# A change to a kernel

A Trainium2 kernel in raw Bass. Each change is traced through the code before it is run; then its result is given, and at the end why.

## The inputs

From the reference program:

~~~python
D_MODEL = 1024
BATCH = 1
SEQ = 512
DEPTH = 2
HEAD_DIM = 64
N_HEADS = D_MODEL // HEAD_DIM
SB_HEADS = N_HEADS // 2
NSA_HEADS = N_HEADS - SB_HEADS
NSA_KV_GROUPS = 2
FOX_HEADS = N_HEADS
CMP_LEN = 32
CMP_STRIDE = 16
SEL_LEN = 64
SEL_TOP = 16
WINDOW = 512
N_BRANCH = 3
Q_BLOCK = 128
ROPE_THETA = 500000.0
ROT_DIM = HEAD_DIM // 4
D_FF = 256 * ((8 * D_MODEL // 3 + 255) // 256)
CONV_WIDTH = 3
NORM_EPS = 1e-6
N_EVEN = (DEPTH + 1) // 2
N_ODD = DEPTH // 2
SB_W = SB_HEADS * HEAD_DIM
NSA_QW = NSA_HEADS * HEAD_DIM
NSA_KVW = NSA_KV_GROUPS * HEAD_DIM
EVEN_SPLITS = (SB_W, SB_W, SB_W, NSA_QW) + (NSA_KVW,) * 6 + (NSA_HEADS * N_BRANCH,)
EVEN_IN = sum(EVEN_SPLITS)
FOX_W = FOX_HEADS * HEAD_DIM
ODD_SPLITS = (FOX_W, FOX_W, FOX_W, FOX_HEADS)
ODD_IN = sum(ODD_SPLITS)
N_ATT_HEADS = 8
ATT_W = N_ATT_HEADS * HEAD_DIM
N_IDX_HEADS = 4
IDX_DIM = HEAD_DIM
INDEX_TOPK_MAX = 256
D_SSM = D_MODEL
SSM_HEAD_DIM = 64
N_SSM_HEADS = D_SSM // SSM_HEAD_DIM
N_GROUPS = 2
def setup_inputs(seed=0):
    out = dict(first_inputs(seed))
    for name, value in second_inputs(seed + 1).items():
        if name != "x":
            out[name + "_2"] = value
    return out
def setup_inputs(seed=0):
    import zlib
    import numpy as np
    out = dict(_drawn_inputs(seed))
    spreads = {}
    factors = {'attn_norm': 3.016,
     'ev_cmp_pos_k': 8.0,
     'ffn_conv_b': 3.983,
     'final_norm': 2.742,
     'b_ada_2': 2.801,
     'norm_g_2': 3.016,
     'conv_b_2': 8.0,
     'd_skip_2': 3.855,
     'ssm_norm_g_2': 4.88}
    for name, (base, spread) in spreads.items():
        noise = np.random.default_rng([zlib.crc32(name.encode()), seed]).standard_normal(out[name].shape)
        drawn = base * np.exp(spread * noise) if base else spread * noise
        out[name] = jnp.asarray(drawn.astype(out[name].dtype))
    for name, factor in factors.items():
        out[name] = (out[name] * factor).astype(out[name].dtype)
    return out
~~~

## The kernel

This version passes the check below. Parts that the changes do not touch are left out, as marked.

~~~python
# ... lines 1 to 3 stand in the diff
from concourse import mybir
F32 = mybir.dt.float32
F32R = mybir.dt.float32r
BF16 = mybir.dt.bfloat16
ALU = mybir.AluOpType
ACT = mybir.ActivationFunctionType
AX = mybir.AxisListType
P = 128
D = 1024
KD = D // P
SEQ = 512
NT = SEQ // P
DH = 64
# ... lines 17 to 23 left out
NCMP = 31
CMP_LEN = 32
CMP_STRIDE = 16
TOPK = 128
RAW = 5
# ... lines 29 to 34 stand in the diff
    return [(layer, j // KD, j % KD) for j in range(first, first + (2 if n < 2 else 1))]
def stream():
    tiles = []
    def full(name, layer, cols):
        for k in range(KD):
            tiles.append((name, layer, k * P, cols))
    def proj(name, layer, start, width):
        for i in range(0, width, P):
            full(name, layer, list(range(start + i, start + min(i + P, width))))
    def tall(name, layer, kt, first=0):
# ... lines 45 to 56 left out
    sq, sk, sv, nq, kc, vc, ksl, vsl, kwn, vwn, g = 0, 512, 1024, 1536, 2048, 2176, 2304, 2432, 2560, 2688, 2816
# ... lines 58 to 76 left out
        for part in range(3):
# ... lines 78 to 103 left out
def vec_layout():
    at, n = {}, 0
# ... lines 106 to 114 left out
        at[name, layer] = n
# ... lines 116 to 132 left out
def constants():
# ... lines 134 to 147 left out
    def rope(rot, theta, pos):
        half = rot // 2
# ... lines 150 to 185 left out
    put(b, CB, "strictT", np.where(i[:, None] >= i[None, :], NEG, 0.0))
    put(b, CB, "cmp", np.repeat(np.where(seen, 0.0, NEG)[:, :, None, :], 4, axis=2))
    sn = np.zeros((96, 16), np.float32)
    for q in range(3):
# ... lines 190 to 195 stand in the diff
    def __getitem__(self, at):
        p, part, k, f = at
        return self.parts[part][p, k, f]
class Signal:
    def __init__(self, sem, known, final=False):
        self.sem, self.known, self.count, self.at = sem, known or {}, 0, {}
        self.final = final
    def mark(self, key=None, n=1):
        self.count += n
        assert key is None or key not in self.at, key
        self.at[key] = self.count
        return self.sem, n
# ... lines 208 to 227 stand in the diff
def build(nc, ins, out, known=None, final=False):
    stream_of, x_in, vec_in, cf_in, cb_in, rot_in = ins
    tiles = stream()
    kinds = ["PE" if t[0].startswith("ev_cmp") else "DVE" if t[0] == "w_ada_2" else "split" for t in tiles[::KD]]
    place = np.cumsum([k == "split" for k in kinds]) - 1
    splits = [p for p, k in enumerate(kinds) if k == "split"]
    ada_panel = dict(zip([st for l in range(2) for n in range(FC) for st in ada_steps(l, n)],
                         [p for p, k in enumerate(kinds) if k == "DVE"]))
    n_tiles = stream_of.shape[0] * KD
    with ExitStack() as ctx:
        def sb(name, shape, dt=F32):
            return ctx.enter_context(nc.sbuf_tensor(name, shape, dt))
# ... lines 240 to 252 left out
        arena_r = nc.alloc_sbuf_tensor_at("arena_r", [P, ARENA], F32R, offset=arena_at)
        psum = [ctx.enter_context(nc.psum_tensor(f"bank{i}", [P, SEQ], F32)) for i in range(NBANK)]
        mean_bank = ctx.enter_context(nc.psum_tensor("mean_bank", [P, SEQ], F32))
# ... lines 256 to 263 stand in the diff
        const_landed = ctx.enter_context(nc.semaphore("const_landed"))
        out_stored = ctx.enter_context(nc.semaphore("out_stored"))
        def cst(name):
            o, w = CF[name]
            return cf[:, o:o + w]
        def cstb(name):
            o, w = CB[name]
            return cb[:, o:o + w]
# ... lines 272 to 274 left out
        class Area:
            def __init__(self, base=0):
                self.at = base
            def take(self, *shape):
                n = int(np.prod(shape))
                a = arena[:, self.at:min(self.at + n, ARENA)]
                self.at += n
                assert self.at <= ARENA, self.at
                if len(shape) == 2:
                    a = a.rearrange("p (a b) -> p a b", a=shape[0])
                elif len(shape) == 3:
                    a = a.rearrange("p (a b c) -> p a b c", a=shape[0], b=shape[1])
                return a
            def take_r(self, *shape):
                at = self.at
                self.take(int(np.prod(shape)))
                a = arena_r[:, at:self.at]
                if len(shape) == 2:
                    return a.rearrange("p (a b) -> p a b", a=shape[0])
                return a.rearrange("p (a b c) -> p a b c", a=shape[0], b=shape[1])
            def take16(self, n):
                a = arena[:, self.at:self.at + n // 2].bitcast(BF16)
                self.at += n // 2
                return a
        ident = cst("ident")
        identb = cstb("ident")
        tile_no = [0]
        def mm(pe, *args, done=None, ends=None, **kw):
            i = pe.matmul(*args, **kw)
            if done is not None:
                i.then_inc(*filled.mark(done))
                if ends is not None:
                    filled.at["panel", ends] = filled.count
            elif ends is not None:
                i.then_inc(*filled.mark(("panel", ends)))
            return i
        def tp(pe, *args, done=None):
            i = pe.transpose(*args)
            if done is not None:
                i.then_inc(*filled.mark(done))
            return i
        def landed(eng, panel):
            eng.wait_ge(panel_landed[panel % RAW], 16 * (panel // RAW + 1))
# ... lines 318 to 330 left out
        def pe_linear(pe, key, n, rhs, rows, ready):
            bank = banks.take(pe, (key, n))
            for k in range(rows):
# ... lines 334 to 336 left out
                last = k == rows - 1
                mm(pe, bank[:, :], lhsT=hi, rhs=rhs[:, 0, k, :], start=(k == 0), stop=False)
                mm(pe, bank[:, :], lhsT=hi, rhs=rhs[:, 1, k, :], start=False, stop=False)
                mm(pe, bank[:, :], lhsT=lo, rhs=rhs[:, 0, k, :], start=False, stop=last,
                   done=(key, n) if last else None, ends=ends)
            banks.panel_of[key, n] = (tile_no[0] - 1) // KD
        def pe_turn(pe, key, n, src, width=P):
            pe.wait_ge(*act_made[key, "T", n])
            bank = banks.take(pe, (key, "nat", n))
            for t in range(NT):
                tp(pe, bank[:, t * width:(t + 1) * width], src[0:width, t * P:(t + 1) * P], ident[0:width, 0:width],
                   done=(key, "nat", n) if t == NT - 1 else None)
        def turned_bank(key, n, width=P):
# ... lines 350 to 385 left out
        def act_square(act, key, src, k, waits):
# ... lines 387 to 390 left out
            act.activation(hv[:, k % 4, :], src[:, k, :], ACT.Square).then_inc(*act_made.mark((key, "sq", k)))
        def pe_mean(pe, key, k):
            pe.wait_ge(*act_made[key, "sq", k])
            mm(pe, mean_bank[:, :], lhsT=cst("mean_d"), rhs=hv[:, k % 4, :], start=(k == 0), stop=(k == KD - 1),
               done=(key, "m", k))
        def dve_inverse(dve, key, r, bank, last):
            dve.wait_ge(*filled[last])
            dve.tensor_scalar(r, bank, EPS, None, ALU.add).then_inc(*dve_made.mark((key, "eps")))
# ... lines 399 to 403 left out
        def norm(key, gain, free=None, mod=None, to_x=False):
# ... lines 405 to 419 left out
            def dve_part(dve):
# ... lines 421 to 424 left out
                for k in range(KD + 1):
# ... lines 426 to 433 left out
                    if k and not to_x:
# ... lines 435 to 438 left out
                        else:
                            dve.wait_ge(*act_made[(key, j), "hi"])
                            dve.scalar_tensor_tensor(out=lo, in0=hv[:, j % 4, :], scalar=mod[1](j),
                                                     in1=hi.bitcast(F32), op0=ALU.add, op1=ALU.subtract)\
                               .then_inc(*dve_made.mark(((key, j), "lo")))
# ... lines 444 to 450 stand in the diff
                for w in ready:
                    pe.wait_ge(*w)
# ... lines 453 to 459 stand in the diff
                           done=None if extra else (key, "s", i))
                        for j, (a, b, c, w) in enumerate(extra):
                            for wt in w:
                                pe.wait_ge(*wt)
                            mm(pe, bank[:, c:c + b.shape[-1]], lhsT=a, rhs=b, start=False, stop=j == len(extra) - 1,
                               done=(key, "s", i) if j == len(extra) - 1 else None)
                    if 2 <= i < M + 2:
                        j = i - 2
# ... lines 468 to 474 stand in the diff
                    if i >= 3:
                        j = i - 3
# ... lines 477 to 488 stand in the diff
                        if i >= 3:
                            act.wait_ge(*filled[key, "t", i - 3])
# ... lines 491 to 497 stand in the diff
                        if j >= 3:
                            act.wait_ge(*filled[key, "o", j - 3])
# ... lines 500 to 505 stand in the diff
                        W = maps[i]["width"]
                        dve.wait_ge(*filled[key, "s", i])
                        if i >= 3:
                            dve.wait_ge(*act_made[key, "p", i - 3])
                        dve.tensor_reduce(mx(i), banks[key, "s", i][:, 0:W], AX.X, ALU.max, negate=True)\
                           .then_inc(*dve_made.mark((key, "max", i)))
                    if 1 <= i < M + 1:
                        j = i - 1
                        dve.wait_ge(*act_made[key, "p", j])
                        dve.reciprocal(sm(j), sm(j)).then_inc(*dve_made.mark((key, "inv", j)))
# ... lines 516 to 519 left out
                    if 2 <= i < M + 2 and not on_act[i - 2]:
# ... lines 521 to 527 left out
                        banks.drain((key, "t", j), "dve_made")
                    if i >= 3:
# ... lines 530 to 534 left out
                        if m["add"] is not None:
                            dve.wait_ge(*m["add"])
                            dve.scalar_tensor_tensor(out=m["out"], in0=o, scalar=sm(j), in1=m["out"], op0=ALU.mult,
                                                     op1=ALU.add).then_inc(*dve_made.mark((key, "out", j)))
                        else:
# ... lines 540 to 545 stand in the diff
                for w in waits:
                    pe.wait_ge(*w)
                for k in range(n):
                    bank = banks.take(pe, (key, k))
                    for t in range(NT):
                        tp(pe, bank[:, t * P:(t + 1) * P], src[:, t, k * P:(k + 1) * P], ident,
                           done=(key, k) if t == NT - 1 else None)
            def act_part(act):
                for w in free:
                    act.wait_ge(*w)
                for k in range(0, n, 2):
                    act.wait_ge(*filled[key, k])
                    act.activation(dst[:, k, :], banks[key, k][:, :], ACT.Copy).then_inc(*act_made.mark((key, k)))
                    banks.drain((key, k), "act_made")
            def dve_part(dve):
                for w in free:
                    dve.wait_ge(*w)
                for k in range(1, n, 2):
                    dve.wait_ge(*filled[key, k])
                    dve.tensor_copy(dst[:, k, :], banks[key, k][:, :]).then_inc(*dve_made.mark((key, k)))
                    banks.drain((key, k), "dve_made")
# ... lines 567 to 569 left out
        def turned_parts(key, src, dst, waits):
            def pe_part(pe):
                for w in waits:
                    pe.wait_ge(*w)
                for k in range(KD):
                    bank = banks.take(pe, (key, k))
                    for t in range(NT):
                        tp(pe, bank[:, t * P:(t + 1) * P], src[:, t, k * P:(k + 1) * P], ident,
                           done=(key, k) if t == NT - 1 else None)
# ... lines 579 to 582 left out
            def dve_part(dve):
                for k in range(KD):
                    dve_lo(dve, dst[:, 0, k, :], dst[:, 1, k, :], banks[key, k][:, :], (key, k))
                    banks.drain((key, k), "dve_made")
# ... lines 587 to 589 left out
        def project(items, ready, rtmp, vt, table=None):
# ... lines 591 to 613 left out
            def act_part(act):
                for i, it in enumerate(items):
# ... lines 616 to 618 left out
                    else:
# ... lines 620 to 622 left out
                        if kind == "turn":
                            j = turns.index(i)
                            if j >= 2:
                                prev = items[turns[j - 2]]
# ... lines 627 to 654 left out
        def item(key, n, kind, dst=None, **kw):
            return dict(key=key, n=n, kind=kind, dst=dst, **kw)
        def back_to_x(key, src, rows, ready, nxt, gate=None):
# ... lines 658 to 670 left out
        def dve_residual(dve, key, gate=None):
            for n in range(KD):
# ... lines 673 to 680 left out
                banks.drain((key, n), "dve_made")
# ... lines 682 to 689 left out
        def dve_conv_taps(dve, key, n, cv, ws):
# ... lines 691 to 699 left out
            banks.drain((key, n), "dve_made")
        def rope_parts(key, n, dst, table, width=SEQ):
# ... lines 702 to 707 left out
            def dve_part(dve, tmp):
                dve.wait_ge(*filled[key, "rot", n])
                dve.tensor_tensor(tmp, banks[key, "rot", n][:, 0:width], sin, ALU.mult)\
                   .then_inc(*dve_made.mark((key, "sin", n)))
                banks.drain((key, "rot", n), "dve_made")
                dve.tensor_tensor(dst, dst, cos, ALU.mult).then_inc(*dve_made.mark((key, "cos", n)))
                dve.wait_ge(*dve_made[key, "cos", n])
                dve.tensor_tensor(dst, dst, tmp, ALU.add).then_inc(*dve_made.mark((key, "roped", n)))
            return pe_part, dve_part
# ... lines 717 to 725 stand in the diff
        x_nat = A.take(NT, D)
        def pe_start(pe):
            pe.wait_ge(x_landed, 16)
            pe.wait_ge(const_landed, 48)
        def all_consts(eng):
            eng.wait_ge(const_landed, 48)
        then(pe=pe_start, act=all_consts, dve=all_consts, pool=all_consts)
        then(turned("x", x_nat, xT, KD, []))
        prog["pe"].append(lambda pe: [pe_mean(pe, "h0", k) for k in range(KD)])
        prog["act"].append(lambda act: [act_square(act, "h0", xT, k, [turned_at("x")(k)]) for k in range(KD)])
        prog["act"].append(lambda act: keep_up(act, "act", ("kvc", 0)))
        prog["dve"].append(lambda dve: keep_up(dve, "dve", ("kvc", 0)))
        then(norm("h0", ("attn_norm", 0)))
        A = Area()
        sq, sk = A.take(4, SEQ), A.take(4, SEQ)
# ... lines 741 to 758 stand in the diff
        items += [item("nq", n, "rope", nq[:, n, :], scale=SCALE) for n in range(4)]
        items += [item("vsw", n, "turn", vsw[:, n, :, :]) for n in range(2)]
        items += [item("gates", 0, "turn", gates, width=24, func=ACT.Sigmoid)]
        items += [item("sk", n, "copy", sk[:, n, :]) for n in range(4)]
        items += [item("sq", n, "copy", sq[:, n, :], scale=SCALE) for n in range(4)]
        items += [item("sv", n, "turn", sv[:, :, n * P:(n + 1) * P]) for n in range(4)]
        def dve_rot(dve):
            dve.wait_ge(rot_landed, 16)
        then(dve=dve_rot)
        then(project(items, h_at("h0"), rtmp, vt, ROPE8))
        def dve_kin(dve):
            for n, name in enumerate(("pos_k", "pos_v")):
                dve.wait_ge(*act_made["kvc", n])
                o = VEC[name, 0]
                pos = vec[:, o:o + CMP_LEN].rearrange("p (l c) -> p l c", c=1).to_broadcast([P, CMP_LEN, NCMP])
                for half in range(2):
                    ls = slice(half * CMP_STRIDE, (half + 1) * CMP_STRIDE)
                    first = half * CMP_STRIDE
                    src = kvc[:, n, first:first + NCMP * CMP_STRIDE].rearrange("p (c l) -> p l c", l=CMP_STRIDE)
                    dve.tensor_tensor(kin[:, n, ls, :], src, pos[:, ls, :], ALU.add)\
                       .then_inc(*dve_made.mark(("kin", n, half)))
        then(dve=dve_kin)
        rope_c = rope_parts("kcr", 0, kcr[:, 0:NCMP], ("perm8", cst("cosc"), cst("sinc")), NCMP)
        def pe_compress(pe):
            for n in range(2):
                for half in range(2):
                    pe.wait_ge(*dve_made["kin", n, half])
# ... lines 786 to 792 left out
        def act_compress(act):
# ... lines 794 to 796 left out
            banks.drain(("cmp", 0), "act_made")
            act.wait_ge(*filled["cmp", 1])
            act.activation(vcn[0:NCMP, :], banks["cmp", 1][0:NCMP, 0:P], ACT.Copy).then_inc(*act_made.mark("vcn"))
            banks.drain(("cmp", 1), "act_made")
        def dve_compress(dve):
            rope_c[1](dve, rtmp[:, 0, 0:NCMP])
        then(pe=pe_compress, act=act_compress, dve=dve_compress)
# ... lines 804 to 806 left out
        def pe_cmp(pe):
            pe.wait_ge(*dve_made["kcr", "roped", 0])
            pe.wait_ge(*dve_made["nq", "roped", 3])
            pe.wait_ge(*act_made["vcn"])
            for qt in range(NT):
# ... lines 812 to 819 left out
                for half in range(2):
                    bank = banks.take(pe, ("ct", qt, half))
                    for j in range(4):
                        h = 4 * half + j
                        tp(pe, bank[0:32, j * P:(j + 1) * P], cpx[:, 32 * h:32 * h + 32], ident,
                           done=("ct", qt, half) if j == 3 else None)
                bank = banks.take(pe, ("co", qt))
                for h in range(8):
# ... lines 828 to 830 left out
                    mm(pe, bank[:, h * DH:(h + 1) * DH], lhsT=cpt[0:NCMP, h // 4, (h % 4) * P:(h % 4 + 1) * P],
                       rhs=vcn[0:NCMP, g * DH:(g + 1) * DH], start=True, stop=True,
                       done=("co", qt) if h == 7 else None)
        def act_cmp(act):
            for qt in range(NT):
                act.wait_ge(*dve_made["csub", qt, 1])
                act.activation(cpx, cpx, ACT.Exp).then_inc(*act_made.mark(("cexp", qt)))
                for half in range(2):
                    act.wait_ge(*filled["ct", qt, half])
                    if qt:
                        act.wait_ge(*filled["co", qt - 1])
                    act.activation(cpt[0:32, half, :], banks["ct", qt, half][0:32, :], ACT.Copy)\
                       .then_inc(*act_made.mark(("cpt", qt, half)))
                    banks.drain(("ct", qt, half), "act_made")
        def dve_cmp(dve):
            for qt in range(NT):
                if qt:
                    dve.wait_ge(*filled["ct", qt - 1, 1])
                for g in range(2):
# ... lines 850 to 858 left out
                    banks.drain(("cs", qt, g), "dve_made")
# ... lines 860 to 862 left out
                dve.tensor_tensor(by_head(cpx), by_head(cpx), seen, ALU.mult).then_inc(*dve_made.mark(("c01", qt)))
                dve.wait_ge(*dve_made["c01", qt])
                dve.tensor_reduce(den, by_head(cpx), AX.X, ALU.add).then_inc(*dve_made.mark(("cden", qt)))
# ... lines 866 to 868 left out
                dve.tensor_tensor(den, den, dzero, ALU.add).then_inc(*dve_made.mark(("cd1", qt)))
# ... lines 870 to 872 left out
                if qt == 0:
                    dve.wait_ge(*act_made["gates", "turned", 0])
                dve.tensor_tensor(den, den, gates[:, qt, 0:24:3], ALU.mult).then_inc(*dve_made.mark(("cg", qt)))
                dve.wait_ge(*dve_made["cg", qt])
                dve.wait_ge(*filled["co", qt])
                dve.tensor_tensor(onat[:, qt, 512:1024].rearrange("p (h c) -> p h c", h=8),
                                  by_head(banks["co", qt][:, :]),
                                  den.rearrange("p (h c) -> p h c", c=1).to_broadcast([P, 8, DH]), ALU.mult)\
                   .then_inc(*dve_made.mark(("cout", qt)))
                banks.drain(("co", qt), "dve_made")
        then(pe=pe_cmp, act=act_cmp, dve=dve_cmp)
        def small_cols(base, i, n=3):
            return small[:, base + i % n:base + i % n + 1]
        maps = []
        for b in range(2):
            for h in range(8):
                g, c = divmod(h, 4)
                r = slice(DH * g, DH * g + DH)
                for qt in range(NT):
                    W = (qt + 1) * P
                    maps.append(dict(
                        q=nq[r, c, qt * P:W], k=ksw[r, b, 0:W], width=W,
                        masks=[(identb, cstb("causal"), qt * P, ())],
                        v=lambda t, b=b, g=g: vsw[:, b, t, g * DH:(g + 1) * DH],
# ... lines 897 to 986 stand in the diff
        then(back_to_x("mix0", oT, KD, lo_of("ot0"), "f0"))
        csil, mod, gsc = small[:, 64:72], small[:, 80:128], small[:, 128:144]
        prog["act"].insert(1, lambda act: act.activation(csil, vec[:, VEC["c", 0]:VEC["c", 0] + KD], ACT.Silu)
                           .then_inc(*act_made.mark("csil")))
        def ffn(layer, nxt, hfree, arena_free):
            key = f"f{layer}"
            then(norm(key, ("ffn_norm", layer), hfree))
            A = Area()
# ... lines 995 to 1020 left out
            def dve_mod(dve, l, b):
# ... lines 1022 to 1026 left out
                banks.drain(("mod", l, b), "dve_made")
# ... lines 1028 to 1036 left out
            def parts(first):
# ... lines 1038 to 1094 left out
        then(act=act_rot)
        then(norm("h1", ("attn_norm", 1), filled[("f0", "b"), FC - 1]))
        A = Area()
# ... lines 1098 to 1101 left out
        rest, rest2 = PT1[:, 0, :], PT1[:, 1, :]
# ... lines 1103 to 1139 left out
        items = [item("f", 0, "own", do=dve_f)]
# ... lines 1141 to 1143 left out
        then(act=lambda act: act.wait_ge(*filled[("f0", "y"), KD - 1]), dve=lambda dve: dve.wait_ge(*filled[("f0", "y"), KD - 1]))
        then(project(items, h_at("h1"), None, vt1))
        then(act=act_f, dve=dve_cum)
        maps = []
# ... lines 1148 to 1163 left out
        then(act=lambda act: [act_square(act, "L0h", xT, k, [dve_made["xn", "scaled", k]]) for k in range(KD)],
             pe=lambda pe: [pe_mean(pe, "L0h", k) for k in range(KD)])
        ROPE32 = ("perm32", rot[:, 0, :], rot[:, 1, :])
        def block2(l, nxt, hfree, arena_free):
# ... lines 1168 to 1188 left out
            onat = A.take(NT, 512)
            Pb = A.take(3, SEQ)
            rtmp = relu = Area(A.at).take(2, SEQ)
            PT = A.take(3, SEQ)
# ... lines 1193 to 1198 left out
            items = [item(K + "qi", n, "rope", qi[:, n, :]) for n in range(2)]
# ... lines 1200 to 1417 left out
            def dve_ssd(dve):
# ... lines 1419 to 1433 left out
                for g in range(2):
                    dve.wait_ge(*act_made[K + "cb", g])
                    c3 = cbt[:, g, :].rearrange("p (t w) -> p t w", t=NT)
                    tri = cst("causalT").rearrange("p (t w) -> p t w", t=1).to_broadcast([P, NT, P])
# ... lines 1438 to 1445 left out
                for t in range(NT - 1):
# ... lines 1447 to 1453 left out
                    for g in range(2):
# ... lines 1455 to 1459 left out
                        else:
                            dve.wait_ge(*act_made[K + "cd"])
                            dve.wait_ge(*dve_made[K + "st", t - 1, g])
                            prev = st[:, t - 1, g * 512:(g + 1) * 512].rearrange("p (h c) -> p h c", h=8)
# ... lines 1464 to 1507 left out
            at = A.at
# ... lines 1509 to 1559 left out
            def pe_gn(pe):
                for g in range(2):
                    bank = banks.take(pe, (K + "gn", "mean", g))
                    for j in range(4):
                        pe.wait_ge(*act_made[K + "gn", "sq", 4 * g + j])
                        mm(pe, bank[:, :], lhsT=cst("mean_g"), rhs=sq2[:, 4 * g + j, :], start=(j == 0), stop=(j == 3),
                           done=(K + "gn", "mean", g) if j == 3 else None)
# ... lines 1567 to 1607 left out
            def dve_merge(dve):
                for n in range(0, KD, 2):
                    for m in (n, n + 1):
                        keep_up(dve, "dve", (K + "ya", m))
                    for m in (n, n + 1):
                        keep_up(dve, "dve", (K + "gls", m))
                        for j, key in enumerate(("ya", "ys")):
# ... lines 1615 to 1618 left out
                            banks.drain((K + key, m), "dve_made")
                        dve.wait_ge(*pool_made[K + "mg", m])
                        dve_lo(dve, mg[:, 0, m, :], mg[:, 1, m, :], sg[:, m % 2, 0, :], (K + "mg", m))
            def pool_merge(pool):
                for n in range(KD):
                    for j in range(2):
                        pool.wait_ge(*dve_made[K + "tg", n, j])
                    pool.tensor_tensor(sg[:, n % 2, 0, :], sg[:, n % 2, 0, :], sg[:, n % 2, 1, :], ALU.add)\
                        .then_inc(*pool_made.mark((K + "mg", n)))
# ... lines 1628 to 1632 left out
        A = Area()
        y_nat = A.take(NT, D)
        def pe_back(pe):
            for k in range(KD):
                pe.wait_ge(*dve_made["fin", "scaled", k])
            for t in range(NT):
                for half in range(2):
                    bank = banks.take(pe, ("back", t, half))
                    for j in range(4):
                        tp(pe, bank[:, j * P:(j + 1) * P], xT[:, half * 4 + j, t * P:(t + 1) * P], ident,
                           done=("back", t, half) if j == 3 else None)
        def act_back(act):
            act.wait_ge(*filled["L1out", KD - 1])
            for t in range(NT):
# ... lines 1647 to 1649 left out
                banks.drain(("back", t, 0), "act_made")
# ... lines 1651 to 1654 left out
        def dve_back(dve):
            for t in range(NT):
# ... lines 1657 to 1659 left out
                banks.drain(("back", t, 1), "dve_made")
        then(pe=pe_back, act=act_back, dve=dve_back)
# ... lines 1662 to 1664 left out
        def _(sp):
            for i in range(n_panels):
                if i >= RAW:
                    old = i - RAW
                    kind = kinds[old]
                    sp.wait_ge(*(dve_made["w_lo", old] if kind == "split" else filled["panel", old] if kind == "PE"
                                 else dve_made["ada panel", old]))
                sp.dma_start(ring[:, i % RAW, :, :].rearrange("p k w -> p (k w)"), stream_of[i])\
                  .then_inc(panel_landed[i % RAW], 16)
        @block.scalar
        def _(act):
            act.dma_start(x_nat, x_in.rearrange("(t p) d -> p t d", p=P)).then_inc(x_landed, 16)
            act.dma_start(vec[:, :], vec_in).then_inc(const_landed, 16)
            act.dma_start(cf[:, :], cf_in).then_inc(const_landed, 16)
# ... lines 1679 to 1699 stand in the diff
    assert len(tiles) % KD == 0
    a = np.zeros((len(tiles) // KD, P, KD, P), np.float32)
    for t, (name, layer, row, cols) in enumerate(tiles):
        w = inputs[name][layer]
        d = a[t // KD, :, t % KD, :]
        if isinstance(cols, str):
# ... lines 1706 to 1740 left out
def kernel(**inputs):
# ... lines 1742 to 1748 left out
    def program(known, final=False):
        nc = bacc.Bacc("TRN2", target_bir_lowering=False, num_devices=1)
        ins = [nc.dram_tensor(n + "_dram", a.shape, mybir.dt.from_np(a.dtype), kind="ExternalInput").ap()
               for n, a in arrays.items()]
        out = nc.dram_tensor("out_dram", (SEQ, D), F32, kind="ExternalOutput").ap()
        return nc, build(nc, ins, out, known, final)
    _, known = program(None)
    _, known = program(known)
    nc, _ = program(known, final=True)
    r = run(nc, [{n + "_dram": a for n, a in arrays.items()}], core_ids=[0])
    return np.asarray(r.results[0]["out_dram"]).reshape(1, SEQ, D)
~~~

## The check

Each version is built for the chip and then run in the instruction-level simulator with its race detector on. The run must end, and the outputs must be finite and agree with the reference within bounds. A version can fail by a data race, a semaphore race, a deadlock, NaN or inf, wrong values, a read of memory that it has not written, or a refusal by the build. The simulator fills memory that was never written with NaN and refuses most reads of bytes that still belong to an earlier tile.

## Change 1, to the kernel above

~~~diff
--- before.py
+++ after.py
@@ -1,3 +1,4 @@
+from collections.abc import Iterator
 from contextlib import ExitStack
 import numpy as np
 import concourse.bass as bass
@@ -29,6 +30,7 @@
 PARTS = 3
 ARENA = 22850
 NBANK = 7
+ALL_BANKS = tuple(range(NBANK))
 LAYERS = 2
 def ada_steps(layer, n):
     first = 2 * n if n < 2 else n + 2
@@ -190,6 +192,20 @@
         sn[32 * q + np.arange(16), np.arange(16)] = -1.0
     put(b, CB, "selneg", sn)
     return f, b, rot
+def finish(steps):
+    if isinstance(steps, Iterator):
+        for _ in steps:
+            pass
+def alternate(order, *parts):
+    def program(functions):
+        def run(eng):
+            steps = [f(eng) if f else iter(()) for f in functions]
+            for i in order:
+                next(steps[i], None)
+            for rest in steps:
+                finish(rest)
+        return run
+    return [program(functions) for functions in zip(*parts)]
 class Pair:
     def __init__(self, hi, lo):
         self.parts = hi, lo
@@ -208,20 +224,22 @@
     def __getitem__(self, key):
         return self.sem, self.known.get(key, 1) if not self.final else self.known[key]
 class Banks:
-    def __init__(self, aps, signals, order, drained, panel_of):
-        self.aps, self.signals = aps, signals
-        self.number = {key: n for n, key in enumerate(order or [])}
-        self.known, self.order, self.drained = drained, [], {}
-        self.last_panel, self.panel_of = panel_of, {}
-    def take(self, pe, key):
-        n = len(self.order)
-        self.order.append(key)
-        if n >= NBANK:
-            name, count = self.known.get(self.order[n - NBANK]) if self.known else (next(iter(self.signals)), 1)
+    def __init__(self, places, signals, known):
+        self.places, self.signals, self.known = places, signals, known or {}
+        self.at, self.drained, self.last, self.turn, self.panel_of = {}, {}, {}, {}, {}
+        self.last_panel = self.known.get("panel_of")
+    def take(self, pe, key, pool=ALL_BANKS):
+        n = self.turn.get(pool, 0)
+        self.turn[pool] = n + 1
+        place = pool[n % len(pool)]
+        if place in self.last:
+            name, count = self.known["drained"][self.last[place]] if self.known else (next(iter(self.signals)), 1)
             pe.wait_ge(self.signals[name].sem, count)
-        return self.aps[n % NBANK]
+        self.last[place] = key
+        self.at[key] = place
+        return self.places[place]
     def __getitem__(self, key):
-        return self.aps[self.number[key] % NBANK if self.number else 0]
+        return self.places[self.known["at"][key] if self.known else 0]
     def drain(self, key, name):
         self.drained[key] = (name, self.signals[name].count)
 SIGNALS = ["bank_filled", "act_made", "dve_made", "pool_made"]
@@ -256,8 +274,9 @@
         signals = {name: Signal(ctx.enter_context(nc.semaphore(name)), known and known["signals"][name], final)
                    for name in SIGNALS}
         filled, act_made, dve_made, pool_made = (signals[n] for n in SIGNALS)
-        banks = Banks(psum, signals, known and known["order"], known and known["drained"],
-                      known and known["panel_of"])
+        places = dict(enumerate(psum))
+        places[NBANK] = mean_bank
+        banks = Banks(places, signals, known)
         panel_landed = [ctx.enter_context(nc.semaphore(f"panel_landed{i}")) for i in range(RAW)]
         rot_landed = ctx.enter_context(nc.semaphore("rot_landed"))
         x_landed = ctx.enter_context(nc.semaphore("x_landed"))
@@ -444,7 +463,7 @@
             return act_part, pe_part, dve_part
         def h_at(key):
             return lambda k: dve_made[(key, k), "lo"]
-        def softmax_maps(key, maps, Pb, PT, mx, sm, ready, deferred=None):
+        def softmax_maps(key, maps, Pb, PT, mx, sm, ready, two=ALL_BANKS, out=ALL_BANKS):
             M = len(maps)
             on_act = [i % 2 == 0 for i in range(M)]
             def pe_part(pe):
@@ -453,7 +472,7 @@
                 for i in range(M + 3):
                     if i < M:
                         m = maps[i]
-                        bank = banks.take(pe, (key, "s", i))
+                        bank = banks.take(pe, (key, "s", i), two)
                         W = m["width"]
                         extra = m["masks"]
                         mm(pe, bank[:, 0:W], lhsT=m["q"], rhs=m["k"], start=True, stop=not extra,
@@ -468,7 +487,7 @@
                         m = maps[j]
                         n = m["width"] // P
                         pe.wait_ge(*act_made[key, "p", j])
-                        bank = banks.take(pe, (key, "t", j))
+                        bank = banks.take(pe, (key, "t", j), two)
                         for t in range(n):
                             tp(pe, bank[:, t * P:(t + 1) * P], Pb[:, j % 3, t * P:(t + 1) * P], ident,
                                done=(key, "t", j) if t == n - 1 else None)
@@ -477,12 +496,13 @@
                         m = maps[j]
                         n = m["width"] // P
                         pe.wait_ge(*(act_made if on_act[j] else dve_made)[key, "pt", j])
-                        bank = banks.take(pe, (key, "o", j))
+                        bank = banks.take(pe, (key, "o", j), out)
                         for t in range(n):
                             mm(pe, bank[:, 0:DH], lhsT=PT[:, j % 3, t * P:(t + 1) * P], rhs=m["v"](t), start=(t == 0),
                                stop=(t == n - 1), done=(key, "o", j) if t == n - 1 else None)
+                    yield
             def act_part(act):
-                for i in range(M + 2):
+                for i in range(M + 3):
                     if i < M:
                         W = maps[i]["width"]
                         act.wait_ge(*dve_made[key, "max", i])
@@ -491,7 +511,7 @@
                         act.activation(Pb[:, i % 3, 0:W], banks[key, "s", i][:, 0:W], ACT.Exp, bias=mx(i),
                                        accum_out=sm(i)).then_inc(*act_made.mark((key, "p", i)))
                         banks.drain((key, "s", i), "act_made")
-                    if i >= 2 and on_act[i - 2]:
+                    if 2 <= i < M + 2 and on_act[i - 2]:
                         j = i - 2
                         W = maps[j]["width"]
                         act.wait_ge(*filled[key, "t", j])
@@ -500,6 +520,7 @@
                         act.activation(PT[:, j % 3, 0:W], banks[key, "t", j][:, 0:W], ACT.Copy)\
                            .then_inc(*act_made.mark((key, "pt", j)))
                         banks.drain((key, "t", j), "act_made")
+                    yield
             def dve_part(dve):
                 for i in range(M + 3):
                     if i < M:
@@ -540,6 +561,7 @@
                             dve.tensor_scalar(m["out"], o, sm(j), None, ALU.mult)\
                                .then_inc(*dve_made.mark((key, "out", j)))
                         banks.drain((key, "o", j), "dve_made")
+                    yield
             return act_part, pe_part, dve_part
         def turned(key, src, dst, n, waits, free=()):
             def pe_part(pe):
@@ -717,9 +739,8 @@
         prog = {"act": [], "pe": [], "dve": [], "pool": []}
         def then(parts=None, **kw):
             if parts is not None:
-                prog["act"].append(parts[0])
-                prog["pe"].append(parts[1])
-                prog["dve"].append(parts[2])
+                for e, f in zip(("act", "pe", "dve", "pool"), parts):
+                    prog[e].append(f)
             for e, f in kw.items():
                 prog[e].append(f)
         A = Area()
@@ -741,18 +762,21 @@
         sv = A.take(NT, 512)
         nq = A.take(4, SEQ)
         onat = A.take(NT, D)
-        nsa_at = A.at
-        kvc = A.take(2, SEQ)
         ksw = A.take(2, SEQ)
         vsw = A.take(2, NT, P)
         gates = A.take(NT, 24)
         kcr = A.take(32)
         vcn = A.take(P)
-        rtmp = A.take(2, SEQ)
-        cpx, cpt = A.take(256), A.take(2, SEQ)
-        vt = A.take(2, SEQ)
-        kin = Area(A.at).take(2, CMP_LEN, NCMP)
+        B = Area(A.at)
+        kvc = B.take(2, SEQ)
+        kin = B.take(2, CMP_LEN, NCMP)
+        rtmp = B.take(2, SEQ)
+        cpx, cpt = B.take(256), B.take(2, SEQ)
+        vt = B.take(2, SEQ)
         Pb, PT = A.take(3, SEQ), A.take(3, SEQ)
+        def lower(area):
+            return [area.take((NT - kt) * P) for kt in range(NT)]
+        za, sp, aa = lower(A), lower(A), lower(A)
         ROPE8 = ("perm8", rot[:, 0, :], rot[:, 1, :])
         items = [item("kvc", n, "copy", kvc[:, n, :]) for n in range(2)]
         items += [item("ksw", n, "rope", ksw[:, n, :]) for n in range(2)]
@@ -897,90 +921,103 @@
                         out=onat[:, qt, 512 + h * DH:512 + (h + 1) * DH],
                         gate=gates[:, qt, 3 * h + 1 + b:3 * h + 2 + b],
                         add=dve_made["cout", qt] if b == 0 else dve_made["nsa", "out", h * NT + qt]))
-        then(softmax_maps("nsa", maps, Pb, PT, lambda i: small_cols(32, i), lambda i: small_cols(36, i, 6),
-                          [dve_made["vsw", "turned", 1], dve_made["nq", "roped", 3]]))
-        A = Area(nsa_at)
-        za = A.take(2, SEQ)
-        sp = A.take(2, NT, SEQ)
-        aa = A.take(NT, SEQ)
+        nsa = softmax_maps("nsa", maps, Pb, PT, lambda i: small_cols(32, i), lambda i: small_cols(36, i, 6),
+                           [dve_made["vsw", "turned", 1], dve_made["nq", "roped", 3], dve_made["cout", NT - 1]],
+                           (4, 5, 6), (NBANK,))
+        SB, STEPS = 8, 8
+        def from_kt(bank, kt):
+            return bank[:, kt * P:SEQ]
         def pe_sb(pe):
             pe.wait_ge(*dve_made["sv", "turned", 3])
-            def scores(h):
+            def scores(h, kt):
                 r = slice(DH * (h % 2), DH * (h % 2) + DH)
-                for kt in range(NT - 1, -1, -1):
-                    bank = banks.take(pe, ("z", h, kt))
-                    mm(pe, bank[:, kt * P:SEQ], lhsT=sk[r, h // 2, kt * P:(kt + 1) * P], rhs=sq[r, h // 2, kt * P:SEQ],
-                       start=True, stop=True, done=("z", h, kt))
-            def sums(h):
-                for kt in range(NT - 1, -1, -1):
-                    bank = banks["z", h, kt]
-                    pe.wait_ge(*pool_made["sp", h, kt])
-                    mm(pe, bank[:, kt * P:(kt + 1) * P], lhsT=identb, rhs=cstb("strictT"), start=False, stop=False,
-                       skip_group_check=True)
-                    mm(pe, bank[:, kt * P:SEQ], lhsT=cst("tri"), rhs=sp[:, h % 2, kt, kt * P:SEQ], start=False,
-                       stop=(kt == NT - 1), skip_group_check=True, done=("r", h, kt) if kt == NT - 1 else None)
-                    for jt in range(kt + 1, NT):
-                        mm(pe, bank[:, jt * P:SEQ], lhsT=cst("nones"), rhs=sp[:, h % 2, jt, jt * P:SEQ], start=False,
-                           stop=(jt == NT - 1), skip_group_check=True, done=("r", h, kt) if jt == NT - 1 else None)
+                bank = banks.take(pe, ("z", h, kt), (kt,))
+                mm(pe, from_kt(bank, kt), lhsT=sk[r, h // 2, kt * P:(kt + 1) * P], rhs=sq[r, h // 2, kt * P:SEQ],
+                   start=True, stop=True, done=("z", h, kt))
+            def sums(h, kt):
+                bank = banks["z", h, kt]
+                pe.wait_ge(*pool_made["sp", h, kt])
+                mm(pe, bank[:, kt * P:(kt + 1) * P], lhsT=identb, rhs=cstb("strictT"), start=False, stop=False,
+                   skip_group_check=True)
+                for jt in range(kt, NT):
+                    mm(pe, from_kt(bank, jt), lhsT=cst("tri" if jt == kt else "nones"), rhs=sp[jt], start=False,
+                       stop=(jt == NT - 1), skip_group_check=True, done=("r", h, kt) if jt == NT - 1 else None)
             def values(h):
                 for kt in range(NT):
                     pe.wait_ge(*act_made["a", h, kt])
-                bank = banks.take(pe, ("so", h))
+                bank = banks.take(pe, ("so", h), (NBANK,))
                 for qt in range(NT):
                     for kt in range(qt + 1):
-                        mm(pe, bank[:, qt * DH:(qt + 1) * DH], lhsT=aa[:, kt, qt * P:(qt + 1) * P],
+                        mm(pe, bank[:, qt * DH:(qt + 1) * DH], lhsT=aa[kt][:, (qt - kt) * P:(qt - kt + 1) * P],
                            rhs=sv[:, kt, h * DH:(h + 1) * DH], start=(kt == 0), stop=(kt == qt),
                            done=("so", h) if (qt, kt) == (NT - 1, NT - 1) else None)
-            scores(0)
-            for h in range(8):
-                sums(h)
-                if h + 1 < 8:
-                    scores(h + 1)
-                values(h)
+            for step in range(SB * STEPS + 4):
+                h, r = divmod(step, STEPS)
+                if h < SB and r < NT:
+                    scores(h, NT - 1 - r)
+                if h < SB and r >= 5:
+                    for kt in ((3, 2), (1,), (0,))[r - 5]:
+                        sums(h, kt)
+                if h and r == 2:
+                    values(h - 1)
+                yield
         def act_sb(act):
-            act.wait_ge(*filled["nsa", "o", 63])
-            for h in range(8):
-                for kt in range(NT - 1, -1, -1):
-                    b = kt % 2
-                    z = banks["z", h, kt][:, kt * P:SEQ]
-                    t = za[:, b, kt * P:SEQ]
-                    act.wait_ge(*filled["z", h, kt])
-                    if h or kt < NT - 2:
-                        prev = (h, kt + 2) if kt + 2 < NT else (h - 1, kt - 2)
-                        act.wait_ge(*dve_made["sp0", prev[0], prev[1]])
-                    act.activation(t, z, ACT.Abs).then_inc(*act_made.mark(("z1", h, kt)))
-                    act.wait_ge(*act_made["z1", h, kt])
-                    act.activation(t, t, ACT.Exp, scale=-1.0).then_inc(*act_made.mark(("z2", h, kt)))
-                    act.wait_ge(*act_made["z2", h, kt])
-                    act.activation(t, t, ACT.Ln, bias=1.0).then_inc(*act_made.mark(("z3", h, kt)))
-                for kt in range(NT - 1, -1, -1):
-                    act.wait_ge(*filled["r", h, kt])
-                    if h:
-                        act.wait_ge(*filled["so", h - 1])
-                    act.activation(aa[:, kt, kt * P:SEQ], banks["z", h, kt][:, kt * P:SEQ], ACT.Exp)\
-                       .then_inc(*act_made.mark(("a", h, kt)))
-                    banks.drain(("z", h, kt), "act_made")
+            def head(h, kt):
+                act.wait_ge(*filled["z", h, kt])
+                if h:
+                    act.wait_ge(*dve_made["sp0", h - 1, kt])
+                act.activation(za[kt], from_kt(banks["z", h, kt], kt), ACT.Abs).then_inc(*act_made.mark(("z1", h, kt)))
+                act.wait_ge(*act_made["z1", h, kt])
+                act.activation(za[kt], za[kt], ACT.Exp, scale=-1.0).then_inc(*act_made.mark(("z2", h, kt)))
+            def weights(h, kt):
+                act.wait_ge(*filled["r", h, kt])
+                if h:
+                    act.wait_ge(*filled["so", h - 1])
+                act.activation(aa[kt], from_kt(banks["z", h, kt], kt), ACT.Exp).then_inc(*act_made.mark(("a", h, kt)))
+                banks.drain(("z", h, kt), "act_made")
+            for step in range(SB * STEPS + 4):
+                h, r = divmod(step, STEPS)
+                if h and r == 0:
+                    weights(h - 1, 0)
+                if h < SB and r < NT:
+                    head(h, NT - 1 - r)
+                if h < SB and r == 4:
+                    for kt in range(NT - 1, -1, -1):
+                        act.wait_ge(*act_made["z2", h, kt])
+                        act.activation(za[kt], za[kt], ACT.Ln, bias=1.0).then_inc(*act_made.mark(("z3", h, kt)))
+                if h < SB and r >= 6:
+                    for kt in ((3, 2), (1,))[r - 6]:
+                        weights(h, kt)
+                yield
         def dve_sb(dve):
-            for h in range(8):
-                for kt in range(NT - 1, -1, -1):
-                    dve.wait_ge(*act_made["z3", h, kt])
-                    if h >= 2:
-                        dve.wait_ge(*filled["r", h - 2, 0])
-                    dve.scalar_tensor_tensor(out=sp[:, h % 2, kt, kt * P:SEQ], in0=banks["z", h, kt][:, kt * P:SEQ],
-                                             scalar=0.0, in1=za[:, kt % 2, kt * P:SEQ], op0=ALU.max, op1=ALU.add)\
-                       .then_inc(*dve_made.mark(("sp0", h, kt)))
-                dve.wait_ge(*filled["so", h])
-                dve.tensor_copy(onat[:, :, h * DH:(h + 1) * DH],
-                                banks["so", h][:, 0:NT * DH].rearrange("p (t c) -> p t c", t=NT))\
-                   .then_inc(*dve_made.mark(("sbout", h)))
-                banks.drain(("so", h), "dve_made")
+            for step in range(SB * STEPS + 4):
+                h, r = divmod(step, STEPS)
+                if h < SB and r == 4:
+                    for kt in range(NT - 1, -1, -1):
+                        dve.wait_ge(*act_made["z3", h, kt])
+                        if h:
+                            dve.wait_ge(*filled["r", h - 1, 0])
+                        dve.scalar_tensor_tensor(out=sp[kt], in0=from_kt(banks["z", h, kt], kt), scalar=0.0,
+                                                 in1=za[kt], op0=ALU.max, op1=ALU.add)\
+                           .then_inc(*dve_made.mark(("sp0", h, kt)))
+                if h and r == 2:
+                    o = h - 1
+                    dve.wait_ge(*filled["so", o])
+                    dve.tensor_copy(onat[:, :, o * DH:(o + 1) * DH],
+                                    banks["so", o][:, 0:NT * DH].rearrange("p (t c) -> p t c", t=NT))\
+                       .then_inc(*dve_made.mark(("sbout", o)))
+                    banks.drain(("so", o), "dve_made")
+                yield
         def pool_sb(pool):
-            for h in range(8):
-                for kt in range(NT - 1, -1, -1):
-                    pool.wait_ge(*dve_made["sp0", h, kt])
-                    d = sp[:, h % 2, kt, kt * P:(kt + 1) * P]
-                    pool.tensor_tensor(d, d, cst("strict"), ALU.mult).then_inc(*pool_made.mark(("sp", h, kt)))
-        then(pe=pe_sb, act=act_sb, dve=dve_sb, pool=pool_sb)
+            for step in range(SB * STEPS + 4):
+                h, r = divmod(step, STEPS)
+                if h < SB and r == 4:
+                    for kt in range(NT - 1, -1, -1):
+                        pool.wait_ge(*dve_made["sp0", h, kt])
+                        d = sp[kt][:, 0:P]
+                        pool.tensor_tensor(d, d, cst("strict"), ALU.mult).then_inc(*pool_made.mark(("sp", h, kt)))
+                yield
+        then(alternate([0, 1] * (SB * STEPS + 4), (act_sb, pe_sb, dve_sb, pool_sb), (*nsa, None)))
         oT = Area().take_r(2, KD, SEQ)
         then(act=lambda act: keep_up(act, "act", ("mix0", 0)), dve=lambda dve: keep_up(dve, "dve", ("mix0", 0)))
         then(turned_parts("ot0", onat, oT, [dve_made["sbout", 7], dve_made["nsa", "out", 63]]))
@@ -1679,21 +1716,21 @@
             act.dma_start(cb[:, :], cb_in).then_inc(const_landed, 16)
             act.dma_start(rot[:, :, :].rearrange("p a b -> p (a b)"), rot_in[:, 0:2 * SEQ]).then_inc(rot_landed, 16)
             for part in prog["act"]:
-                part(act)
+                finish(part(act))
         @block.tensor
         def _(pe):
             for part in prog["pe"]:
-                part(pe)
+                finish(part(pe))
         @block.vector
         def _(dve):
             for part in prog["dve"]:
-                part(dve)
+                finish(part(dve))
         @block.gpsimd
         def _(pool):
             for part in prog["pool"]:
-                part(pool)
+                finish(part(pool))
     assert tile_no[0] == n_tiles, (tile_no[0], n_tiles)
-    return {"signals": {n: dict(s.at) for n, s in signals.items()}, "order": list(banks.order),
+    return {"signals": {n: dict(s.at) for n, s in signals.items()}, "at": dict(banks.at),
             "drained": dict(banks.drained), "panel_of": dict(banks.panel_of)}
 def pack_stream(inputs):
     tiles = stream()
~~~

### Trace

1. The hunks, in order.
- Import of `Iterator`; `ALL_BANKS` = (0..6).
- `finish`, `alternate`: per engine, two generators stepped in the order 0,1,0,1.
- `Banks`: pools of places; `take` waits on the drain of `self.last[place]`.
- `places[7] = mean_bank`.
- `softmax_maps`: pools `two` and `out`, `yield`s, ScalarE loop to M+3.
- `then` accepts a fourth part (pool).
- Arena: `kvc, kin, rtmp, cpx, cpt, vt` move to area `B`, which starts where `Pb, PT, za, sp, aa` start.
- `nsa` uses banks (4,5,6) and 7; `ready` gains `dve_made["cout", 3]`.
- `pe_sb/act_sb/dve_sb/pool_sb` become 68-step generators; z bank = kt, `so` in place 7; `act.wait_ge(*filled["nsa","o",63])` is removed.
- Engine blocks call `finish`; `known` returns `"at"`.

2. Space. Common head in fp32 columns: sq, sk 4096; sv 2048; nq 2048; onat 4096; ksw 1024; vsw 1024; gates 96; kcr 32; vcn 128; sum 14592. A then adds Pb 1536, PT 1536 and three times 512+384+256+128 = 1280, ending at 21504. B adds 1024, 992, 1024, 256, 1024, 1024, ending at 19936. Both are below `ARENA = 22850`.

3. Overlaps, relative to 14592. B: kvc 0–1024, kin 1024–2016, rtmp 2016–3040, cpx 3040–3296, cpt 3296–4320, vt 4320–5344. A: Pb 0–1536, PT 1536–3072, za 3072–4352 (za[0] 3072–3584, za[1] 3584–3968, za[2] 3968–4224, za[3] 4224–4352), sp 4352–5632, aa 5632–6912. So za[3] lies over the last 96 columns of cpt and the first 32 of vt.

4. Does the first write of za[3] follow the last read of cpt? `alternate` runs the sb step first. ScalarE step 0: `head(0,3)` waits `filled["z",0,3]` and writes `za[3]` on all partitions. The last cpt reader is the `("co",3)` matmul group. TensorE issues `("z",0,3)` after it and marks the same semaphore `filled` with a higher count. The Trainium skill, "TensorE: Matmul & The Clock Gate", states that matmuls start and end in program order. The count therefore covers `("co",3)`. The ScalarE writes of cpt are covered through the `co` matmuls if they wait for `("cpt", qt, half)`; those lines are left out. The vt readers are TensorE turns in `project`, earlier on the same count. Closed by `act.wait_ge(*filled["z", h, kt])`.

5. cpx against za[0] and PT. cpx's last writer is the VectorE multiply marked `("c01", qt)`, behind the ScalarE Exp, and its last readers are the `ct` transposes, which wait on it, and the VectorE reduce into `den`; VectorE work on cpx precedes `("cout",3)`. za[0] is first written at step 3, after `filled["z",0,0]`, which TensorE issues after nsa step 0 waited `dve_made["cout",3]`. Pb[0] is written after `dve_made["nsa","max",0]`, which follows `filled["nsa","s",0]`, again behind `cout 3`. PT follows later still. rtmp, kin and kvc users are earlier than `cout 3` on VectorE or earlier on TensorE, and the ScalarE copies into kvc are covered by `dve.wait_ge(*act_made["kvc", n])` in `dve_kin`. sp[kt] over vt is written after `z3`, behind `filled["z",0,kt]`. The new `ready` entry carries these.

6. Place 7. Its earlier user is `pe_mean` for "h0", not taken through `Banks`; its VectorE reader precedes `cout 3` on `dve_made`, and the first take, `("nsa","o",0)` at step 3, follows that wait. The next user, norm "f0", follows `turned_parts("ot0")`, whose TensorE part waits `sbout 7` and `nsa out 63`. Sequence on TensorE: o(j) at nsa step j+3; `so(h-1)` at sb step 8h+2. At step 10: sb takes `so 0`, waiting for the drain of o(6), done in VectorE nsa step 9. nsa step 10 takes o(7), waiting `sbout 0`, in VectorE sb step 10, which waits `filled["so",0]`. No cycle. Last: `so 7` at step 66 after o(62); o(63) in nsa step 66 after `sbout 7`. `bank[:, qt*DH...]` groups run one after another, each opened by `start=(kt == 0)`; the Trainium skill, "PSUM — Partial Sum Buffer", says that start clears bits, not data, so finished columns stay.

7. Pool (4,5,6), one turn counter for s and t. Order: s0→4, s1→5, s2→6, t0→4, s3→5, t1→6, s4→4, t2→5. s(i) waits for the drain of t(i-4)... checked by slots: s4 follows t0 in bank 4, so s(i) follows t(i-4), and t2 follows s3 in bank 5, so t(j) follows s(j+1). t0 is drained at step 2, s4 is taken at step 4; s3 is drained in ScalarE step 3, t2 is taken at step 4. Every wait points to an earlier step. At the end s63 is turn 124, t61 125, t62 126, t63 127: t62 follows t60 (turn 123), t63 follows s63; both are drained earlier. First takes wait on `self.last`, the latest ALL_BANKS key there, all drained by `cout 3` or `act_cmp`. `self.last` is shared by pools, so later ALL_BANKS takes wait on `z(7,kt)`, drained in `weights`.

8. One head on banks 0–3, steps 8h+r. TensorE r=0..3 writes z(h,3..0). ScalarE `head` reads each with Abs. At r=4 ScalarE runs Ln; VectorE reads the bank after `z3`, which follows `z1` by waits, so the two engines never share the bank. GpSimd writes only `sp[kt][:, 0:P]` in SBUF. `sums(h,kt)` waits `pool_made["sp",h,kt]`, behind `sp0`, so TensorE adds to the bank after both readers. It reads sp[jt] for jt ≥ kt; the order 3,2,1,0 has already waited on those. Shapes: `from_kt(bank, jt)` and `sp[jt]` both have (4-jt)·128 columns. No other start lands in bank kt between `scores` and `sums`. `weights` reads after `filled["r",h,kt]`.

9. Reuse of the single buffers. za[kt]: `dve_made["sp0",h-1,kt]` before Abs. sp[kt]: `filled["r",h-1,0]` is the last sums of head h-1, at step 8(h-1)+7, and covers the GpSimd write through its wait. aa[kt]: `filled["so",h-1]`, issued at step 8h+2, before `weights(h,3)` at 8h+6. `values(h-1)` at 8h+2 waits `("a",h-1,kt)`, made at 8(h-1)+6, +7 and 8h. `aa[kt][:, (qt-kt)*P...]` matches `from_kt`. Bank 3: z(h,3) at 8h waits the drain at 8(h-1)+6; bank 0: z(h,0) at 8h+3 waits the drain at 8h. All closed.

10. Cycles across the two streams. Within a step each engine runs sb, then nsa. Step 8h+4: ScalarE Ln depends only on its own earlier marks; VectorE `sp0` follows; TensorE needs it only at 8h+5. Step 8h+6: ScalarE `weights(h,3)` needs sums from 8h+5. Step 8h: `weights(h-1,0)` needs sums from 8h-1. nsa same-step waits between engines run TensorE s(i), VectorE max, ScalarE p(i); TensorE t(i-2), copy; and TensorE o(i-3), VectorE out(i-3); none points into a later sb step. nsa has 67 steps against 68; `next(steps[i], None)` absorbs the spare. For pool, `None` becomes an empty iterator.

11. Builder passes. `drain` records the count straight after its own mark, before any `yield`. Pass one uses place 0 and count 1. Other callers of `softmax_maps` and users of `banks.last_panel` are left out; generator parts are completed by `finish`. onat writes of the two streams go to disjoint columns, both on VectorE.

12. No fault was found in the printed lines. The riskiest new access is ScalarE's write of `za[3]` over cpt and vt at step 0, closed by `act.wait_ge(*filled["z", h, kt])`; next is place 7 shared by `o` and `so`, closed by the wait in `take`. The forecast is a pass, with residual risk in lines left out.

Verdict before the run: it passes the check (chance of passing: 77 in 100).

### Result

The version passed the check.

## Why change 1 passed

A near version failed with a data race:

~~~text
PsumBankConflict: PSUM bank conflict (core 0): PE WRITE(mean_bank) and the earlier DVE READ(mean_bank) both use PSUM bank 7, partitions 0-31, and nothing orders them: the earlier instruction is DVE instruction #132 and engine PE is only synchronized with DVE instructions through #131.
[cut]
~~~

From that version to this one:

~~~diff
--- before.py
+++ after.py
@@ -276,7 +276,5 @@
         filled, act_made, dve_made, pool_made = (signals[n] for n in SIGNALS)
         places = dict(enumerate(psum))
-        places["half"] = mean_bank[:, 0:SEQ // 2]
-        for i in range(4):
-            places["eighth", i] = mean_bank[:, SEQ // 2 + i * DH:SEQ // 2 + (i + 1) * DH]
+        places[NBANK] = mean_bank
         banks = Banks(places, signals, known)
         panel_landed = [ctx.enter_context(nc.semaphore(f"panel_landed{i}")) for i in range(RAW)]
@@ -926,5 +924,5 @@
         nsa = softmax_maps("nsa", maps, Pb, PT, lambda i: small_cols(32, i), lambda i: small_cols(36, i, 6),
                            [dve_made["vsw", "turned", 1], dve_made["nq", "roped", 3], dve_made["cout", NT - 1]],
-                           (4, 5, 6), tuple(("eighth", i) for i in range(4)))
+                           (4, 5, 6), (NBANK,))
         SB, STEPS = 8, 8
         def from_kt(bank, kt):
@@ -945,9 +943,9 @@
                     mm(pe, from_kt(bank, jt), lhsT=cst("tri" if jt == kt else "nones"), rhs=sp[jt], start=False,
                        stop=(jt == NT - 1), skip_group_check=True, done=("r", h, kt) if jt == NT - 1 else None)
-            def values(h, first):
-                for kt in range(first + 2):
+            def values(h):
+                for kt in range(NT):
                     pe.wait_ge(*act_made["a", h, kt])
-                bank = banks.take(pe, ("so", h), ("half",)) if first == 0 else banks["so", h]
-                for qt in (first, first + 1):
+                bank = banks.take(pe, ("so", h), (NBANK,))
+                for qt in range(NT):
                     for kt in range(qt + 1):
                         mm(pe, bank[:, qt * DH:(qt + 1) * DH], lhsT=aa[kt][:, (qt - kt) * P:(qt - kt + 1) * P],
@@ -961,6 +959,6 @@
                     for kt in ((3, 2), (1,), (0,))[r - 5]:
                         sums(h, kt)
-                if h and r in (1, 2):
-                    values(h - 1, 2 * (r - 1))
+                if h and r == 2:
+                    values(h - 1)
                 yield
         def act_sb(act):
@@ -1003,5 +1001,5 @@
                                                  in1=za[kt], op0=ALU.max, op1=ALU.add)\
                            .then_inc(*dve_made.mark(("sp0", h, kt)))
-                if h and r == 3:
+                if h and r == 2:
                     o = h - 1
                     dve.wait_ge(*filled["so", o])
~~~

The tightest place is PSUM bank 7 (`mean_bank`), which the two interleaved streams share: the `("nsa", "o", j)` outputs and the `("so", h)` outputs. Here it is one place, `places[NBANK] = mean_bank`, and both streams take it with `(NBANK,)`. So `if place in self.last:` makes TensorE wait, by `pe.wait_ge(self.signals[name].sem, count)`, for the drain of the previous key, whichever stream held it. Both drains are recorded on `dve_made` straight after the VectorE read.

The near version cut the bank into `places["half"]` and four `places["eighth", i]`, each with its own `self.last` entry. A take then waited only for the previous reader of the same columns. The message reports that gap: "PE WRITE(mean_bank)" against "the earlier DVE READ(mean_bank)" in bank 7, with TensorE synchronized through #131 and the read at #132. The pair is likely the write of the second `o` output into its eighth against the VectorE read of the first; the message does not name it.

The rule comes from the Trainium skill, "PSUM — Partial Sum Buffer": two engines may not touch one bank × quadrant at once, even at different columns, so the guard goes by bank and not by address. The message agrees with it. The pass is a simulator result; the chip is not run.

The trace in hindsight. Step 6 decided it: with place 7 whole, `so 0` waits for the drain of o(6) and o(7) waits for `sbout 0`. It did not state the rule that disjoint columns of one bank still collide, which is why waits kept per group of columns, as in the near version, are not enough. Steps 2 and 3 are false in one size: `kin` takes 2·32·31 = 1984 columns, not 992. B therefore ends at 20928, still below `ARENA`, and relative to 14592 rtmp is 3008–4032, cpx 4032–4288, cpt 4288–5312 and vt 5312–6336. So `za[3]` lies over the last 64 columns of cpx and the first 64 of cpt, not over cpt and vt as steps 3 and 12 say. cpx lies under `za[2]` and `za[3]`, not under `za[0]` and PT as step 5 says, and sp lies over cpt as well as vt. The order of the cpx accesses before the `za[3]` write, which the trace did not examine, rests partly on left-out lines of `pe_cmp` and `dve_cmp`. Steps 4 and 11 rested on left-out lines (the `cpt` waits in `pe_cmp`, the other `softmax_maps` callers, `last_panel`), as did step 6 for the VectorE reader of the "h0" mean; the pass settles these for the simulator only. Step 12 ranked the `za[3]` write above place 7, while the near version broke at bank 7.

To carry over. When a change lets two interleaved streams share a PSUM bank, check that the wait before each TensorE write covers the last ScalarE or VectorE access to the whole bank on those partitions, not only to the same columns.
